# A change to a kernel

A Trainium2 kernel in Tile. Each change is traced through the code before it is run; then its result is given, and at the end why.

## The inputs

From the reference program:

~~~python
D_MODEL = 1024
BATCH = 1
SEQ = 2048
DEPTH = 2
N_MIXERS = 2
N_A_LAYERS = (DEPTH + 1) // 2
N_B_LAYERS = DEPTH // 2
BRANCH = D_MODEL
CONFORMER_K = 31
SHORT_K = 3
ALPHA = (2.0 * DEPTH) ** 0.25
BETA = (8.0 * DEPTH) ** -0.25
LN_EPS = 1e-5
kernel_name = "hybrid_conformer_shortconv_deepnorm_adaln"
_drawn_inputs = setup_inputs
def setup_inputs(seed: int = 0) -> dict:
    key = jax.random.key(seed)
    ks = jax.random.split(key, 20)
    d, e = D_MODEL, BRANCH
    f32 = jnp.float32
    nrm = lambda k, shape, s: jax.random.normal(k, shape, f32) * s
    return {
        "x": nrm(ks[0], (BATCH, SEQ, d), 1.0),
        "c": nrm(ks[1], (BATCH, d), 1.0),
        "ada_w": nrm(ks[2], (DEPTH, d, 3 * d), 0.5 * d ** -0.5),
        "ada_b": nrm(ks[3], (DEPTH, 3 * d), 0.01),
        "a_w_in": nrm(ks[4], (N_A_LAYERS, d, 3 * e), d ** -0.5),
        "a_b_in": nrm(ks[5], (N_A_LAYERS, 3 * e), 0.01),
        "a_conv_w": nrm(ks[6], (N_A_LAYERS, CONFORMER_K, e), CONFORMER_K ** -0.5),
        "a_conv_b": nrm(ks[7], (N_A_LAYERS, e), 0.01),
        "a_ln_g": 1.0 + nrm(ks[8], (N_A_LAYERS, e), 0.02),
        "a_ln_b": nrm(ks[9], (N_A_LAYERS, e), 0.01),
        "a_w_out": nrm(ks[10], (N_A_LAYERS, e, d), BETA * e ** -0.5),
        "a_b_out": nrm(ks[11], (N_A_LAYERS, d), 0.01),
        "b_w_in": nrm(ks[12], (N_B_LAYERS, d, 4 * e), d ** -0.5),
        "b_conv_w": nrm(ks[13], (N_B_LAYERS, SHORT_K, e), SHORT_K ** -0.5),
        "b_w_out": nrm(ks[14], (N_B_LAYERS, e, d), BETA * e ** -0.5),
        "post_ln_g": 1.0 + nrm(ks[15], (DEPTH, d), 0.02),
        "post_ln_b": nrm(ks[16], (DEPTH, d), 0.01),
    }
def setup_inputs(seed=0):
    import zlib
    import numpy as np
    out = dict(_drawn_inputs(seed))
    spreads = {}
    factors = {'ada_b': 8.0,
     'a_b_in': 8.0,
     'a_conv_b': 8.0,
     'a_ln_g': 8.0,
     'a_ln_b': 8.0,
     'a_b_out': 8.0,
     'post_ln_b': 4.099}
    for name, (base, spread) in spreads.items():
        noise = np.random.default_rng([zlib.crc32(name.encode()), seed]).standard_normal(out[name].shape)
        drawn = base * np.exp(spread * noise) if base else spread * noise
        out[name] = __import__('jax').numpy.asarray(drawn.astype(out[name].dtype))
    for name, factor in factors.items():
        out[name] = (out[name] * factor).astype(out[name].dtype)
    return out
~~~

## The kernel

This version passes the check below. Parts that the changes do not touch are left out, as marked.

~~~python
from collections import deque
from contextlib import ExitStack
import concourse.bass as bass
import concourse.tile as tile
from concourse import mybir
from concourse.masks import make_identity
from concourse._compat import with_exitstack
F32 = mybir.dt.float32
F32R = mybir.dt.float32r
AF = mybir.ActivationFunctionType
ALU = mybir.AluOpType
PSUM = bass.MemoryType.PSUM
DRAM = bass.MemoryType.DRAM
P = 128
D = 1024
S = 2048
K = D // P
KH = K // 2
T = 512
NT = T // P
NQ = S // T
KA = 31
KB = 3
HA = KA // 2
DEPTH = 2
# ... lines 26 to 34 stand in the diff
def hybrid_trunk(ctx, tc, x, c, ada_w, ada_b, a_w_in, a_b_in, a_conv_w, a_conv_b,
                 a_ln_g, a_ln_b, a_w_out, a_b_out, b_w_in, b_conv_w, b_w_out,
                 post_ln_g, post_ln_b, out):
    nc = tc.nc
    pool = lambda name, bufs=1, **kw: ctx.enter_context(tc.tile_pool(name=name, bufs=bufs, **kw))
    const = pool("const")
    dram = pool("dram", space=DRAM)
    sb = pool("sb")
    psum = pool("psum", space=PSUM)
    def st(tag, shape, name, dtype=F32):
        return sb.tile(shape, dtype, tag=tag, bufs=BUFS[tag], name=name)
    def bank(tag, name):
        return psum.tile([P, T], F32, tag=tag, bufs=BANKS[tag], name=name)
    chains = {}
    def load(dst, src, chain="w"):
        with ExitStack() as order:
            for key in {"w", chain}:
                if key in chains:
                    order.enter_context(tc.issue_after(chains[key]))
# ... lines 54 to 59 stand in the diff
    def transpose(*args):
        return tc.keep_in_program_order(nc.tensor.transpose(*args))
    clock = [0]
# ... lines 63 to 71 stand in the diff
        waiting[:] = [w for w in waiting if w[0] > clock[0]]
        for job in due:
            job()
    ident = const.tile([P, P], F32, name="ident")
    make_identity(nc, ident)
    ones = const.tile([P, P], F32, name="ones")
    nc.vector.memset(ones, 1.0)
# ... lines 79 to 82 left out
    col = {}
    cols = lambda v: v.rearrange("(j p) -> j p", p=P)
    first = [("c", cols(c[0]), K),
             ("ada_b0", cols(ada_b[0]), 3 * K)]
    second = [("ada_b1", cols(ada_b[1]), 3 * K),
# ... lines 88 to 91 left out
              ("wb", b_conv_w[0].rearrange("k (j p) -> (k j) p", p=P), KB * K)]
    wa = a_conv_w[0].rearrange("k (j p) -> (k j) p", p=P)
    half = KA * K // 2
    def place_columns(ct, g):
        o = 0
# ... lines 97 to 109 stand in the diff
            ct = const.tile([P, n], F32, name=f"cols{gi}")
        nc.vector.tensor_copy(ct, pt[:, :n])
        place_columns(ct, g)
    second_columns = const.tile([P, sum(r[2] for r in second)], F32, name="second_columns")
    place_columns(second_columns, second)
    load_columns(0, first)
    cond = const.tile([P, K], F32, name="cond")
# ... lines 117 to 126 stand in the diff
    h_dram = [dt_([P, 2, HA + S // 2], f"h_dram{e}") for e in range(K)]
    z_dram = dt_([NQ, K, P, T], "z_dram")
    acc_dram = dt_([NQ, K, P, T], "acc_dram")
    cc_dram = dt_([NQ, K, P, T], "cc_dram")
    x1_dram = dt_([NQ, NT, P, D], "x1_dram")
    gb_dram = dt_([2, P, T], "gb_dram")
# ... lines 133 to 141 stand in the diff
    def split(src, hi, lo, eng=None):
        nc.scalar.copy(hi, src)
        (eng or nc.gpsimd).tensor_tensor(lo, src, hi.bitcast(F32), op=ALU.subtract)
    def u_tile(src, name, eng=None):
        hi = st("u", [P, T], name + "h", F32R)
        lo = st("u", [P, T], name + "l", F32R)
# ... lines 148 to 168 stand in the diff
            U["b21"].append(u_tile(fs[1], name + "b21"))
    def u_second(U, f0, f1, name):
        (b11, b21), (b12, b22) = f0, f1
        tt = lambda o, a, b: nc.vector.tensor_tensor(o, a, b, op=ALU.subtract)
        with urgent():
            tt(b11, b12, b11)
# ... lines 175 to 186 stand in the diff
        def __init__(self, w, key, c0, c1, sc, U, before, after):
            self.w, self.key, self.c0, self.c1, self.sc = w, key, c0, c1, sc
            self.U, self.before, self.after = U, before, after
# ... lines 190 to 196 stand in the diff
            while p not in self.parts:
                next(self.gen)
            return self.parts[p]
        def make(self):
            if self.key in kept:
                for n, p in enumerate(PARTS):
                    wt = st("w", [P, 2, KH, P], f"w{self.name}_{p}", F32R)
                    load(wt.bitcast(F32), kept[self.key][n])
                    self.parts[p] = wt
                    yield
                return
            keep = kept[self.key] = dt_([7, P, 2, KH, P], f"kept{self.name}")
            raws = []
            for j, c in enumerate((self.c0, self.c1)):
                raw = st("raw", [P, K, P], f"raw{self.name}_{j}")
# ... lines 212 to 221 stand in the diff
                    src = a12
                elif p == 5:
                    tt(s, a21, a22, op=ALU.add)
# ... lines 225 to 239 stand in the diff
        BLOCK = {1: "b11", 2: "b21", 3: "b22", 4: "t4", 5: "t1", 6: "t2", 7: "t3"}
# ... lines 241 to 247 stand in the diff
            start, stop = first and i == 0, i == KH - 1
            matmul(ps, wt[:, 0, i], uh, start=start, stop=False,
                             skip_group_check=not first)
            matmul(ps, wt[:, 0, i], ul, start=False, stop=False,
                             skip_group_check=not first)
            matmul(ps, wt[:, 1, i], uh, start=False, stop=stop,
                             skip_group_check=not first)
        def evacuate(self, p):
            t, bk = self.t, self.banks
            scale, bias0, bias1 = self.before
# ... lines 258 to 266 stand in the diff
                else:
                    nc.vector.scalar_tensor_tensor(out=t[key], in0=bk[b], scalar=scale, in1=t[key],
                                                   op0=ALU.mult, op1=ALU.add)
            with urgent():
                if p == 1:
                    snap("c11", "x", scale, bias0)
# ... lines 273 to 282 left out
                elif p == 7:
                    add("c22", "x", 1.0)
                    self.after(self, "c22")
                else:
                    self.after(self, "c21")
    def product(pair, p, ks=range(KH)):
        for i in ks:
            pair.mm(p, i)
            if i == KH - 1:
# ... lines 292 to 302 stand in the diff
    ab0 = const.tile([P, 2, K], F32, name="ab0")
    nc.vector.tensor_copy(ab0[:, 0], col["ada_b0"][:, :K])
# ... lines 305 to 323 stand in the diff
                                        ab0[:, m, 2 * i:2 * i + 2], op=ALU.add)
    sh1 = const.tile([P, K], F32, name="sh1")
    sc1 = const.tile([P, K], F32, name="sc1")
    def ada_sum(l, m, h, res):
        o = m * D + h * T
        acc = res[l, m, h] = st("uf", [P, T], f"ada{l}_{m}_{h}")
        for kk in range(0, K, 2):
            raw = st("raw", [P, 2, T], f"adaw{l}_{m}_{h}_{kk}")
            load(raw, ada_w[l, kk * P:(kk + 2) * P, o:o + T].rearrange("(j p) n -> p j n", p=P),
                 "back")
            for j in range(2):
                nc.scalar.activation(raw[:, j], raw[:, j], AF.Identity,
                                     scale=cond[:, kk + j:kk + j + 1])
            if kk == 0:
                nc.gpsimd.tensor_tensor(acc, raw[:, 0], raw[:, 1], op=ALU.add)
            else:
                for j in range(2):
                    nc.gpsimd.tensor_tensor(acc, acc, raw[:, j], op=ALU.add)
            yield
    def modulation_b(m, h, acc):
        mod = (sh1, sc1)[m]
        pm = bank("tp", f"pmb{m}_{h}")
# ... lines 346 to 351 left out
    def fold_gate(l, h, w_out, acc, bias=None):
        sl = slice(h * T, (h + 1) * T)
        grow = st("uf", [P, T], f"grow{l}_{h}")
        load(grow, ada_b[l:l + 1, 2 * D + h * T:2 * D + (h + 1) * T].broadcast_to([P, T]), "back")
        pg = bank("tp", f"pg{l}_{h}")
        matmul(pg, ones, acc, start=True, stop=True)
        nc.vector.tensor_tensor(grow, pg, grow, op=ALU.add)
        nc.gpsimd.tensor_scalar(grow, grow, 1.0 / ALPHA, None, op0=ALU.mult)
        if bias is not None:
# ... lines 361 to 374 stand in the diff
    stats = {}
    carry = const.tile([P, K], F32, name="carry")
    nc.gpsimd.memset(carry, 0.0)
    negb = const.tile([P, K], F32, name="negb")
    def conv_a(e, sc):
        R = HA + 1
        tiles = {}
        even = lambda r: tiles["h"][:, 0, r:r + T]
        odd = lambda r: tiles["h"][:, 1, r + 1:r + 1 + T]
        both = lambda r: tiles["xs"][:, r:r + T]
        name = f"{sc}_{e}"
        def mac(out, src, w, acc, op=ALU.add):
# ... lines 387 to 400 left out
            xs = tiles["xs"] = st("xs", [P, HA + T], f"xs{name}")
# ... lines 402 to 438 left out
        order = [odds.popleft(), odds.popleft()]
# ... lines 440 to 454 left out
    held = [False]
    def statistics(e, q, acc):
# ... lines 457 to 462 left out
        pt = bank("tp", f"pl{q}_{e}")
        for t in range(NT):
            transpose(pt[:, t * P:(t + 1) * P], acc[:, t * P:(t + 1) * P], ident)
        with urgent():
            for t in range(NT):
                nc.vector.bn_stats(stats[q][:, t, e, :], pt[:, t * P:(t + 1) * P])
    def conv_steps(n):
        for _ in range(min(n, len(todo))):
            todo.popleft()()
    w_in_a, w_in_b = a_w_in[0], b_w_in[0]
    half_b = const.tile([P, 2, K], F32, name="half_b")
# ... lines 474 to 492 stand in the diff
        return after
    def after_zz(e, sc):
        def after(pair, key):
            t = pair.t
# ... lines 497 to 507 stand in the diff
        res = []
        for e in range(K):
            res.append(Pair(w_in_a, ("a", e), e * P, D + e * P, sc, U,
                            (0.5, half_b[:, 0, e:e + 1], None), after_ag(e, sc)))
            if e % 2:
                f = e - 1
                res.append(Pair(w_in_a, ("z", f), 2 * D + f * P, 2 * D + e * P, sc, U,
                                (1.0, bias(2, f), bias(2, e)), after_zz(f, sc)))
# ... lines 516 to 521 stand in the diff
        with urgent():
            for t in range(NT):
                nc.vector.bn_aggr(mv[:, :, t], stats[q][:, t])
            nc.gpsimd.tensor_scalar(sb_[:, 1], mv[:, 1], EPS, None, op0=ALU.add)
            nc.gpsimd.tensor_tensor(sb_[:, 0], sb_[:, 1], mhalf.broadcast_to([P, NT]), op=ALU.pow)
            nc.vector.scalar_tensor_tensor(out=sb_[:, 1], in0=mv[:, 0], scalar=-1.0, in1=sb_[:, 0],
                                           op0=ALU.mult, op1=ALU.mult)
        rows = []
        for i in range(2):
            pt = bank("tp", f"pb{q}_{i}")
# ... lines 532 to 537 left out
        for e in range(K):
            v = st("uf", [P, T], f"v{q}_{e}")
            load(v, acc_dram[q, e], "n")
            zz = st("uf", [P, T], f"zz{q}_{e}")
            load(zz, z_dram[q, e], "n")
            with urgent():
                nc.vector.tensor_tensor(v, rows[0], v, op=ALU.mult)
                nc.vector.tensor_tensor(v, rows[1], v, op=ALU.add)
                nc.scalar.activation(v, v, AF.Silu, scale=col["ln_g"][:, e:e + 1],
# ... lines 547 to 552 stand in the diff
        for e in range(K):
            v = st("uf", [P, T], f"vb{q}_{e}")
            load(v, cc_dram[q, e], "n")
            with urgent():
                gs.append(u_tile(v, f"gb{q}_{e}", nc.vector if e % 2 else nc.gpsimd))
    def row_tiles(name, src):
# ... lines 559 to 564 left out
    def out_rows(q, l):
        wide = lambda ap: (lambda h: ap[:, h * T:(h + 1) * T].broadcast_to([P, T]))
        rows = [row_tiles(f"g{l}_{q}", wide(post_ln_g[l:l + 1, :])),
                row_tiles(f"b{l}_{q}", wide(post_ln_b[l:l + 1, :]))]
        if l == 0:
            rows.append(row_tiles(f"gb{q}", lambda h: gb_dram[h]))
        return rows
    def mixer_out(q, l, gs, rows, fs=None):
# ... lines 573 to 575 left out
        src, dst = ((ends[0], mid), (mid, ends[1]))[l]
        rts, s6s, late_ = {}, [], deque()
        def residual(t, h):
# ... lines 579 to 583 left out
            if h == 0:
                s6s.append(const.tile([P, 2, 6], F32, tag="s6o", bufs=5, name=f"s6{l}_{q}_{t}"))
        def finish(t, rs, mv):
            eng = nc.gpsimd if l == 0 else nc.vector
            nb = const.tile([P, 1], F32, tag="nb", bufs=6, name=f"nb{l}_{q}_{t}")
            nc.vector.scalar_tensor_tensor(out=nb, in0=mv[:, 0:1], scalar=-1.0, in1=rs,
                                           op0=ALU.mult, op1=ALU.mult)
            for h in range(2):
                r = rts[t, h]
                eng = nc.gpsimd if (t + h) % 2 else nc.vector
                nc.scalar.activation(r, r, AF.Identity, scale=rs, bias=nb)
                eng.tensor_tensor(r, r, g[h], op=ALU.mult)
# ... lines 596 to 602 stand in the diff
                for j in range(4):
                    transpose(pt[:, j * P:(j + 1) * P], rts[t, h][:, j * P:(j + 1) * P], ident)
                with urgent():
                    for j in range(4):
                        k = h * 4 + j
                        nc.scalar.activation(fs[k][:, t * P:(t + 1) * P],
                                             pt[:, j * P:(j + 1) * P], AF.Identity,
                                             scale=sc1[:, k:k + 1], bias=sh1[:, k:k + 1])
# ... lines 611 to 625 left out
        for h in range(2):
# ... lines 627 to 631 left out
            for group in ks:
# ... lines 633 to 635 left out
                for t in range(NT):
# ... lines 637 to 644 left out
                    if len(group) > 1:
                        yield
                if h == 0 and group[0] >= 4:
                    residual(group[0] - 4, 1)
                if len(group) == 1:
# ... lines 650 to 656 stand in the diff
            for hf in range(2):
                nc.gpsimd.tensor_copy(hbs[hf][:, :1], halo_b[:, hf, e:e + 1])
                nc.gpsimd.tensor_copy(halo_b[:, hf, e:e + 1], hbs[hf][:, T:T + 1])
            for hf in range(2):
                views = [hbs[hf][:, 1:1 + T], hbs[1 - hf][:, hf:hf + T], hbs[hf][:, :T]]
                cc = cc_tiles[e, sc, hf] = st("ta", [P, T + 1], f"cc{pair.name}_{hf}")[:, :T]
                nc.scalar.activation(cc, views[0], AF.Identity, scale=wbc(2))
# ... lines 664 to 669 stand in the diff
                hb = t["hb1"] = st("ta", [P, T + 1], f"hb1{pair.name}")
                nc.gpsimd.tensor_tensor(hb[:, 1:], t["c12"], t["c22"], op=ALU.mult)
            elif key == "c21":
                hb = st("ta", [P, T + 1], f"hb0{pair.name}")
                nc.vector.tensor_tensor(hb[:, 1:], pair.banks["x"], t["c11"], op=ALU.mult)
                conv(pair, (hb, t["hb1"]))
        return after
    def after_zb(e, sc):
        def after(pair, key):
# ... lines 679 to 691 stand in the diff
            if key == "c22":
                gate(1, t["c22"], nc.gpsimd)
            if key == "c21":
                gate(0, pair.banks["x"], nc.vector)
                done(0)
            if key in ("c12", "c22") and {"c12", "c22"} <= seen:
                done(1)
        return after
    def pairs_b(sc, U):
        res = []
        for e in range(K):
            res.append(Pair(w_in_b, ("c", e), D + e * P, 2 * D + e * P, sc, U,
                            (1.0, None, None), after_cv(e, sc)))
            res.append(Pair(w_in_b, ("b", e), 3 * D + e * P, e * P, sc, U,
                            (1.0, None, None), after_zb(e, sc)))
        return res
    US = {(l, sc): {n: [] for n in UN} for l in range(2) for sc in range(2)}
    col1 = lambda t: (lambda k: t[:, k:k + 1])
    gs = {(l, q): [] for l in range(2) for q in range(NQ)}
    wanted = deque((e, sc) for sc in range(2) for e in range(K))
    def queue_convs():
        while wanted and all(wanted[0] + (hf,) in windows for hf in range(2)):
            conv_a(*wanted.popleft())
    def u_parts(U, f0, f1, name):
        u_first(U, f0, name)
# ... lines 717 to 755 stand in the diff
    def background_b():
        res = {}
        for h in range(2):
            for _ in ada_sum(1, 2, h, res):
                yield
                yield
        for h in range(2):
            for _ in fold_gate(1, h, b_w_out[0], res[1, 2, h]):
# ... lines 764 to 786 stand in the diff
    def begin_out(q, l, rows):
        if l == 0:
            fu[q] = [st("u", [P, T], f"ub{q}_{k}") for k in range(K)]
        outs[l, q] = mixer_out(q, l, gs[l, q], rows, fu.get(q))
        next(outs[l, q])
    def wait(n, gen):
        for _ in range(n):
            yield
        yield from gen
    def run_out(l, q, *beside):
        for _ in outs[l, q]:
            tick(RATE["o"], *beside)
        for gen in beside:
            for _ in gen:
                pass
    def join_first(sc):
        for i in range(KH):
# ... lines 804 to 866 stand in the diff
def kernel(**inputs):
    import numpy as _np
    import concourse.bacc as _bacc
    import concourse.tile as _tile
    from concourse import mybir as _mybir
    from concourse.bass_utils import run_bass_kernel_spmd as _run
    nc = _bacc.Bacc("TRN2", target_bir_lowering=False, num_devices=1)
    arrays, args = {}, []
    for name in _INS:
# ... lines 876 to 879 left out
        args.append(nc.dram_tensor(f"in_{name}_dram", a.shape, _mybir.dt.from_np(a.dtype),
                                   kind="ExternalInput").ap())
    args.append(nc.dram_tensor("out_0_dram", (S, D), F32, kind="ExternalOutput").ap())
# ... lines 883 to 886 left out
~~~

## The check

Each version is built for the chip and then run in the instruction-level simulator with its race detector on. The run must end, and the outputs must be finite and agree with the reference within bounds. A version can fail by a data race, a semaphore race, a deadlock, NaN or inf, wrong values, a read of memory that it has not written, or a refusal by the build. The simulator fills memory that was never written with NaN and refuses most reads of bytes that still belong to an earlier tile. Tile gives a tile its slot at its first write; tiles of one tag take their slots in the order in which the code first writes them, while other ready work may be reordered; a deadlock over slots is found when the kernel is built.

## Change 1, to the kernel above

~~~diff
--- before.py
+++ after.py
@@ -26,9 +26,9 @@
 ALPHA = (2.0 * DEPTH) ** 0.25
 EPS = 1e-5
 BOOST = 100000
-BUFS = dict(u=56, raw=4, s=1, w=5, ta=8, hin=2, xs=1, pt=1, acc=3, tv=2, uf=6)
+BUFS = dict(u=56, raw=4, s=1, w=5, ta=8, hin=1, xk=2, xs=1, pt=1, acc=3, tv=2, uf=6)
 BANKS = dict(mm=4, tp=2, conv=2)
-RATE = dict(a=3, b=3, o=1)
+RATE = dict(a=3.2, b=3.4, o=1)
 LAG = 8
 LEAD = 3
 @with_exitstack
@@ -54,6 +54,19 @@
             chains[chain] = nc.sync.dma_start(dst, src).ins
     def store(dst, src):
         nc.sync.dma_start(dst, src)
+    late = []
+    def store_late(dst, src, then=None):
+        late.append((dst, src, then))
+    def flush(after=None):
+        with ExitStack() as order:
+            if after is not None:
+                order.enter_context(tc.issue_after(after.ins))
+            for dst, src, _ in late:
+                nc.scalar.dma_start(dst, src)
+        for *_, then in late:
+            if then is not None:
+                then()
+        late.clear()
     urgent = lambda: tc.high_priority(offset=BOOST)
     def matmul(*args, **kw):
         return tc.keep_in_program_order(nc.tensor.matmul(*args, **kw))
@@ -63,9 +76,12 @@
     waiting = []
     def defer(ticks, job):
         waiting.append((clock[0] + ticks, job))
+    due_taps = [0.0]
     def tick(taps, *gens):
         clock[0] += 1
-        conv_steps(taps)
+        due_taps[0] += taps
+        conv_steps(int(due_taps[0]))
+        due_taps[0] -= int(due_taps[0])
         for gen in gens:
             next(gen, None)
         due = [job for at, job in waiting if at <= clock[0]]
@@ -97,13 +113,17 @@
         for key, ap, m in g:
             col[key] = ct[:, o:o + m]
             o += m
-    def load_columns(gi, g, ct=None):
-        n = sum(r[2] for r in g)
-        rt = st("uf", [P, P], f"rt{gi}")
+    rows_in = {}
+    def load_rows(gi, g):
+        rt = st("acc", [P, P], f"rt{gi}")
         o = 0
         for key, ap, m in g:
             load(rt[o:o + m, :], ap)
             o += m
+        return rt
+    def load_columns(gi, g, ct=None):
+        n = sum(r[2] for r in g)
+        rt = rows_in.pop(gi) if gi in rows_in else load_rows(gi, g)
         pt = bank("conv", f"ptc{gi}")
         transpose(pt[:, :n], rt[:n, :], ident[:n, :n])
         if ct is None:
@@ -117,10 +137,12 @@
     nc.scalar.activation(cond, col["c"], AF.Silu)
     w1 = const.tile([P, KA, K], F32, name="w1")
     w2 = const.tile([P, HA + 1, K], F32, name="w2")
+    taps_1 = [("wa0", wa[:half], half)]
+    taps_2 = [("wa1", wa[half:], KA * K - half)]
     def tap_tables():
         flat = w1.rearrange("p k e -> p (k e)")
-        load_columns(2, [("wa0", wa[:half], half)], flat[:, :half])
-        load_columns(3, [("wa1", wa[half:], KA * K - half)], flat[:, half:])
+        load_columns(2, taps_1, flat[:, :half])
+        load_columns(3, taps_2, flat[:, half:])
         nc.vector.tensor_copy(w2[:, 0], w1[:, 0])
         nc.vector.tensor_tensor(w2[:, 1:], w1[:, 2::2], w1[:, 1::2], op=ALU.add)
     dt_ = lambda shape, name: dram.tile(shape, F32, name=name)
@@ -133,9 +155,10 @@
     w_dram = [dt_([2, K, P, 2, T], f"w_dram{l}") for l in range(2)]
     zero = const.tile([P, HA], F32, name="zero")
     nc.gpsimd.memset(zero, 0.0)
-    for e in range(K):
-        for hf in range(2):
-            store(h_dram[e][:, hf, :HA], zero)
+    def zero_windows():
+        for e in range(K):
+            for hf in range(2):
+                store(h_dram[e][:, hf, :HA], zero)
     quarters = lambda ap: ap.rearrange("(s m two) d -> s two m d", s=2, two=2)
     def rows_of(ap, q, t):
         return quarters(ap)[q // 2, q % 2][t * P:(t + 1) * P]
@@ -148,21 +171,19 @@
         split(src, hi, lo, eng)
         return hi, lo
     UN = ("b11", "b21", "t1", "t2", "b22", "t3", "t4")
-    def u_half(src, sc, hf, i, su, bu, name):
-        xk = st("raw", [P, NT, 2, P], f"xk{name}{hf}_{i}")
-        load(xk, quarters(src)[sc, hf][:, 2 * i * P:(2 * i + 2) * P]
-             .rearrange("(t p) (b j) -> p t b j", p=P, b=2), "u")
-        fs = []
-        for b in range(2):
-            k = 2 * i + b
-            pt = bank("tp", f"ptx{name}{hf}_{k}")
-            for t in range(NT):
-                transpose(pt[:, t * P:(t + 1) * P], xk[:, t, b, :], ident)
-            f = st("uf", [P, T], f"uf{name}{hf}_{k}")
-            with urgent():
-                nc.scalar.activation(f, pt, AF.Identity, scale=su(k), bias=bu(k))
-            fs.append(f)
-        return fs
+    def u_columns(xk, hf, k, su, bu, name):
+        pt = bank("tp", f"ptx{name}{hf}_{k}")
+        for t in range(NT):
+            transpose(pt[:, t * P:(t + 1) * P], xk[:, t], ident)
+        f = st("uf", [P, T], f"uf{name}{hf}_{k}")
+        with urgent():
+            nc.scalar.activation(f, pt, AF.Identity, scale=su(k), bias=bu(k))
+        return f
+    def u_block(src, sc, hf, k, su, bu, name, tag):
+        xk = st(tag, [P, NT, P], f"xk{name}{hf}_{k}")
+        load(xk, quarters(src)[sc, hf][:, k * P:(k + 1) * P]
+             .rearrange("(t p) j -> p t j", p=P), "u")
+        return u_columns(xk, hf, k, su, bu, name)
     def u_first(U, fs, name):
         with urgent():
             U["b11"].append(u_tile(fs[0], name + "b11"))
@@ -175,12 +196,34 @@
             U["t1"].append(u_tile(b11, name + "t1", nc.vector))
             U["b22"].append(u_tile(b22, name + "b22"))
             tt(b11, b22, b11)
-            U["t2"].append(u_tile(b11, name + "t2", nc.vector))
+            U["t2"].append(u_tile(b11, name + "t2"))
             tt(b12, b22, b12)
             U["t3"].append(u_tile(b12, name + "t3"))
             t4 = st("uf", [P, T], f"{name}t4")
             tt(t4, b21, b11)
             U["t4"].append(u_tile(t4, name + "t4", nc.vector))
+    def u_stages(U, f0s, f1s, name):
+        tt = lambda o, a, b: nc.vector.tensor_tensor(o, a, b, op=ALU.subtract)
+        pairs = [(*f0, *f1) for f0, f1 in zip(f0s, f1s)]
+        eng = lambda i: nc.vector if i % 2 else nc.gpsimd
+        def add(key, i, src):
+            U[key].append(u_tile(src, f"{name}{i}{key}", eng(i)))
+        with urgent():
+            for i, (b11, b21, b12, b22) in enumerate(pairs):
+                tt(b11, b12, b11)
+                add("t1", i, b11)
+            for i, (b11, b21, b12, b22) in enumerate(pairs):
+                tt(b11, b22, b11)
+                add("t2", i, b11)
+            for i, (b11, b21, b12, b22) in enumerate(pairs):
+                tt(b12, b22, b12)
+                tt(b11, b21, b11)
+            for i, (b11, b21, b12, b22) in enumerate(pairs):
+                add("b22", i, b22)
+            for i, (b11, b21, b12, b22) in enumerate(pairs):
+                add("t3", i, b12)
+            for i, (b11, b21, b12, b22) in enumerate(pairs):
+                add("t4", i, b11)
     kept = {}
     PARTS = (1, 2, 5, 6, 3, 7, 4)
     class Pair:
@@ -190,7 +233,8 @@
             self.name = f"{key[0]}{key[1]}_{sc}"
             self.parts, self.t, self.banks = {}, {}, {}
             self.gen = None
-            self.adds = nc.gpsimd
+            self.adds = (nc.gpsimd, nc.gpsimd)
+            self.tags = dict(x="mm", y="mm", z="mm")
         def part(self, p):
             if self.gen is None:
                 self.gen = self.make()
@@ -212,10 +256,11 @@
                 load(raw, self.w[:, c:c + P].rearrange("(k p) j -> p k j", p=P))
                 raws.append(raw.rearrange("p (i b) j -> p b i j", b=2))
             a11, a12, a21, a22 = raws[0][:, 0], raws[0][:, 1], raws[1][:, 0], raws[1][:, 1]
-            s = st("s", [P, KH, P], f"s{self.name}")
-            tt = self.adds.tensor_tensor
+            tt, tt2 = (eng.tensor_tensor for eng in self.adds)
             for n, p in enumerate(PARTS):
-                src = s
+                if p == 5:
+                    s = st("s", [P, KH, P], f"s{self.name}")
+                src = s if p in (5, 6, 3) else None
                 if p == 1:
                     src = a11
                 elif p == 2:
@@ -225,15 +270,15 @@
                 elif p == 6:
                     tt(s, s, a11, op=ALU.subtract)
                 elif p == 3:
-                    tt(s, a12, s, op=ALU.subtract)
+                    tt2(s, a12, s, op=ALU.subtract)
                 elif p == 7:
-                    tt(a11, a11, a21, op=ALU.subtract)
+                    tt2(a11, a11, a21, op=ALU.subtract)
                     src = a11
                 else:
                     src = a22
                 wt = st("w", [P, 2, KH, P], f"w{self.name}_{p}", F32R)
                 split(src, wt[:, 0], wt[:, 1])
-                store(keep[n], wt.bitcast(F32))
+                store_late(keep[n], wt.bitcast(F32))
                 self.parts[p] = wt
                 yield
         BANK = {1: "x", 6: "x", 7: "x", 4: "x", 2: "y", 5: "z", 3: "z"}
@@ -241,7 +286,7 @@
         def mm(self, p, i):
             b = self.BANK[p]
             if b not in self.banks:
-                self.banks[b] = bank("mm", f"p{b}{self.name}")
+                self.banks[b] = bank(self.tags[b], f"p{b}{self.name}")
             ps, wt = self.banks[b], self.part(p)
             uh, ul = self.U[self.BLOCK[p]][i]
             first = p in (1, 2, 5)
@@ -258,9 +303,10 @@
             def snap(key, b, scale, bias):
                 t[key] = st("ta", [P, T], f"{key}{self.name}")
                 if bias is None:
-                    nc.scalar.copy(t[key], bk[b])
+                    done = nc.scalar.copy(t[key], bk[b])
                 else:
-                    nc.scalar.activation(t[key], bk[b], AF.Identity, scale=scale, bias=bias)
+                    done = nc.scalar.activation(t[key], bk[b], AF.Identity, scale=scale, bias=bias)
+                flush(done)
             def add(key, b, scale):
                 if scale == 1.0:
                     nc.vector.tensor_tensor(t[key], bk[b], t[key], op=ALU.add)
@@ -292,11 +338,12 @@
                 pair.evacuate(p)
     def order_of(n, first=0):
         seq = []
-        for p in range(first, n - 1):
-            last = p + 1 == n - 1
-            seq += [(p, 3), (p + 1, 1), (p, 7), (p + 1, 2), (p + 1, 5)]
-            seq += [(p + 1, 6), (p, 4)] if last else [(p, 4), (p + 1, 6)]
-        return seq + [(n - 1, 7), (n - 1, 3), (n - 1, 4)]
+        for p in range(first, n - 3):
+            seq += [(p, 3), (p + 1, 1), (p, 7), (p + 1, 2), (p + 1, 5), (p, 4), (p + 1, 6)]
+        c, a, b = n - 3, n - 2, n - 1
+        return seq + [(c, 3), (a, 1), (c, 7), (b, 1), (c, 4)] + [
+            (a, 2), (b, 2), (a, 5), (a, 6), (a, 3), (b, 5), (b, 6), (b, 3),
+            (a, 7), (b, 7), (a, 4), (b, 4)]
     mod0 = const.tile([P, KH, 2, 2], F32, name="mod0")
     su0 = lambda k: mod0[:, k // 2, 1, k % 2:k % 2 + 1]
     bu0 = lambda k: mod0[:, k // 2, 0, k % 2:k % 2 + 1]
@@ -305,19 +352,26 @@
     nc.vector.tensor_scalar(ab0[:, 1], col["ada_b0"][:, K:2 * K], 1.0, None, op0=ALU.add)
     def modulation_a(i):
         pm = bank("conv", f"pm{i}")
+        raws = []
+        for j in range(K):
+            raw = st("u", [P, 2, 2 * P], f"adak{i}_{j}")
+            load(raw, ada_w[0, j * P:(j + 1) * P, :2 * D].rearrange("p (m d) -> p m d", m=2)
+                 [:, :, 2 * i * P:(2 * i + 2) * P])
+            raws.append(raw)
+        acc = raws[0]
+        with urgent():
+            nc.vector.tensor_scalar(acc, acc, cond[:, :1], None, op0=ALU.mult)
+            for j in range(1, 4):
+                nc.vector.scalar_tensor_tensor(out=acc, in0=raws[j], scalar=cond[:, j:j + 1],
+                                               in1=acc, op0=ALU.mult, op1=ALU.add)
         for m in range(2):
-            raws = []
-            for jj in range(4):
-                raw = st("u", [P, 2, 2 * P], f"adak{i}_{m}_{jj}")
-                load(raw, ada_w[0, jj * 2 * P:(jj + 1) * 2 * P,
-                                m * D + 2 * i * P:m * D + (2 * i + 2) * P]
-                     .rearrange("(j p) n -> p j n", p=P))
-                raws.append(raw)
             for b in range(2):
                 o = m * 2 + b
-                for j in range(K):
-                    matmul(pm[:, o:o + 1], raws[j // 2][:, j % 2, b * P:(b + 1) * P],
-                                     cond[:, j:j + 1], start=(j == 0), stop=(j == K - 1))
+                for j in range(4, K):
+                    matmul(pm[:, o:o + 1], raws[j][:, m, b * P:(b + 1) * P],
+                           cond[:, j:j + 1], start=(j == 4), stop=False)
+                matmul(pm[:, o:o + 1], acc[:, m, b * P:(b + 1) * P], ones[:, :1],
+                       start=False, stop=True)
         with urgent():
             for m in range(2):
                 nc.vector.tensor_tensor(mod0[:, i, m], pm[:, 2 * m:2 * m + 2],
@@ -361,14 +415,14 @@
             row = st("uf", [P, T], f"gb{l}_{h}")
             load(row, bias[0:1, sl].broadcast_to([P, T]), "back")
             nc.gpsimd.tensor_tensor(row, row, grow, op=ALU.mult)
-            store(gb_dram[h], row)
+            store_late(gb_dram[h], row)
         for k in range(K):
             w = st("raw", [P, 2, T], f"wf{l}_{h}_{k}")
             load(w[:, 1], w_out[k * P:(k + 1) * P, sl], "back")
             nc.gpsimd.tensor_tensor(w[:, 1], w[:, 1], grow, op=ALU.mult)
             wr = w.bitcast(F32R)
             split(w[:, 1], wr[:, 0], wr[:, 1])
-            store(w_dram[l][h, k], w)
+            store_late(w_dram[l][h, k], w)
             yield
     todo = deque()
     ready = {}
@@ -474,19 +528,19 @@
     windows = set()
     def after_ag(e, sc):
         def window(pair, key, hf):
-            store(h_dram[e][:, hf, HA + sc * T:HA + (sc + 1) * T], pair.t[key])
-            windows.add((e, sc, hf))
+            store_late(h_dram[e][:, hf, HA + sc * T:HA + (sc + 1) * T], pair.t[key],
+                       lambda: windows.add((e, sc, hf)))
         def after(pair, key):
             t = pair.t
             hb = half_b[:, 1, e:e + 1]
             if key == "c22":
-                nc.scalar.activation(t["c22"], t["c22"], AF.Tanh, scale=0.5, bias=hb)
+                flush(nc.scalar.activation(t["c22"], t["c22"], AF.Tanh, scale=0.5, bias=hb))
                 nc.vector.scalar_tensor_tensor(out=t["c22"], in0=t["c22"], scalar=1.0, in1=t["c12"],
                                                op0=ALU.add, op1=ALU.mult)
                 window(pair, "c22", 1)
             elif key == "c21":
                 t["c21"] = st("ta", [P, T], f"c21{pair.name}")
-                nc.scalar.activation(t["c21"], pair.banks["x"], AF.Tanh, scale=0.5, bias=hb)
+                flush(nc.scalar.activation(t["c21"], pair.banks["x"], AF.Tanh, scale=0.5, bias=hb))
                 nc.vector.scalar_tensor_tensor(out=t["c21"], in0=t["c21"], scalar=1.0, in1=t["c11"],
                                                op0=ALU.add, op1=ALU.mult)
                 window(pair, "c21", 0)
@@ -497,11 +551,11 @@
             hf = int(key in ("c12", "c22"))
             if key == "c21":
                 t["c21"] = st("ta", [P, T], f"c21{pair.name}")
-                nc.scalar.activation(t["c21"], pair.banks["x"], AF.Silu,
-                                     bias=col["b_in"][:, 2 * K + e + 1:2 * K + e + 2])
+                flush(nc.scalar.activation(t["c21"], pair.banks["x"], AF.Silu,
+                                           bias=col["b_in"][:, 2 * K + e + 1:2 * K + e + 2]))
             else:
-                nc.scalar.activation(t[key], t[key], AF.Silu)
-            store(z_dram[sc * 2 + hf, e + int(key in ("c21", "c22"))], t[key])
+                flush(nc.scalar.activation(t[key], t[key], AF.Silu))
+            store_late(z_dram[sc * 2 + hf, e + int(key in ("c21", "c22"))], t[key])
         return after
     def pairs_a(sc, U):
         bias = lambda m, e: col["b_in"][:, m * K + e:m * K + e + 1]
@@ -516,6 +570,7 @@
         return res
     def a_norm(q, gs):
         assert emitted[q] == K
+        flush()
         held[0] = True
         mv = const.tile([P, 2, NT], F32, tag="mvn", bufs=2, name=f"mv{q}")
         sb_ = const.tile([P, 2, NT], F32, tag="sbn", bufs=2, name=f"sb{q}")
@@ -547,6 +602,8 @@
                                      bias=col["ln_b"][:, e:e + 1])
                 nc.vector.tensor_tensor(v, v, zz, op=ALU.mult)
                 gs.append(u_tile(v, f"ga{q}_{e}"))
+            yield
+        for n in range(6):
             yield
         held[0] = False
     def b_gate(q, gs):
@@ -596,7 +653,7 @@
                 eng.tensor_tensor(r, r, b[h], op=ALU.add)
                 store(dst(t)[:, h * T:(h + 1) * T], r)
             if l == 0:
-                defer(4 if q % 2 else 6, lambda: columns(t))
+                defer(5 if q % 2 else 9, lambda: columns(t))
         def columns(t):
             for h in range(2):
                 pt = bank("tp", f"ptx{q}_{t}_{h}")
@@ -650,7 +707,7 @@
                     yield
     halo_b = const.tile([P, 2, K], F32, name="halo_b")
     nc.gpsimd.memset(halo_b, 0.0)
-    cc_tiles = {}
+    cc_tiles, gates = {}, {}
     def after_cv(e, sc):
         wbc = lambda k: col["wb"][:, k * K + e:k * K + e + 1]
         def conv(pair, hbs):
@@ -664,6 +721,8 @@
                 for k in (1, 0):
                     nc.vector.scalar_tensor_tensor(out=cc, in0=views[2 - k], scalar=wbc(k),
                                                    in1=cc, op0=ALU.mult, op1=ALU.add)
+            for job in gates.pop((e, sc), ()):
+                job()
         def after(pair, key):
             t = pair.t
             if key == "c22":
@@ -679,13 +738,20 @@
             t = pair.t
             seen = t.setdefault("seen", set())
             seen.add(key)
+            def once_there(job):
+                if (e, sc, 1) in cc_tiles:
+                    job()
+                else:
+                    gates.setdefault((e, sc), []).append(job)
             def gate(hf, src, eng):
-                cc = cc_tiles[e, sc, hf]
-                eng.tensor_tensor(cc, src, cc, op=ALU.mult)
+                def job():
+                    cc = cc_tiles[e, sc, hf]
+                    eng.tensor_tensor(cc, src, cc, op=ALU.mult)
+                once_there(job)
             def done(hf):
-                store(cc_dram[sc * 2 + hf, e], cc_tiles[e, sc, hf])
+                once_there(lambda: store_late(cc_dram[sc * 2 + hf, e], cc_tiles[e, sc, hf]))
             if key in ("c11", "c12"):
-                nc.scalar.activation(t[key], t[key], AF.Silu)
+                flush(nc.scalar.activation(t[key], t[key], AF.Silu))
             if key == "c12":
                 gate(0, t["c11"], nc.gpsimd)
                 gate(1, t["c12"], nc.gpsimd)
@@ -717,39 +783,53 @@
         u_second(U, f0, f1, name)
     pa = [pairs_a(sc, US[0, sc]) for sc in range(2)]
     n_a = len(pa[0])
+    early = ((0, 1), (0, 2), (0, 5), (1, 1))
+    def first_products(pairs, ks):
+        for k in ks:
+            for p, r in early:
+                product(pairs[p], r, [k])
     for i in range(KH + 1):
         if i < KH:
+            if i == 2:
+                rows_in[1] = load_rows(1, second)
+            if i == 3:
+                rows_in[2] = load_rows(2, taps_1)
+                rows_in[3] = load_rows(3, taps_2)
             modulation_a(i)
-            f0 = u_half(x, 0, 0, i, su0, bu0, "ua0")
-            f1 = u_half(x, 0, 1, i, su0, bu0, "ua0")
-            u_parts(US[0, 0], f0, f1, f"ua0{i}")
+            fs = [[u_block(x, 0, hf, 2 * i + b, su0, bu0, "ua0", "ta") for b in range(2)]
+                  for hf in range(2)]
+            u_parts(US[0, 0], *fs, f"ua0{i}")
         if i == 0:
             for p in (1, 2, 5):
                 pa[0][0].part(p)
-        if i == 2:
+        if i == 3:
             load_columns(1, second, second_columns)
             nc.vector.tensor_scalar(half_b[:, 0], col["b_in"][:, :K], 0.5, None, op0=ALU.mult)
             nc.vector.tensor_scalar(half_b[:, 1], col["b_in"][:, K:2 * K], 0.5, None,
                                     op0=ALU.mult)
             nc.vector.tensor_scalar(negb, col["conv_b"], -1.0, None, op0=ALU.mult)
-        if i == 3:
+        if i == 4:
             tap_tables()
+            zero_windows()
         if i:
-            for p in (1, 2, 5):
-                product(pa[0][0], p, [i - 1])
+            first_products(pa[0], [i - 1])
+    def slowly(gen):
+        for _ in gen:
+            yield
+            yield
     def background(res):
         w = a_w_out[0]
-        yield from ada_sum(0, 2, 0, res)
-        yield from ada_sum(0, 2, 1, res)
-        yield from ada_sum(1, 0, 0, res)
+        yield from slowly(ada_sum(0, 2, 0, res))
+        yield from slowly(ada_sum(0, 2, 1, res))
+        yield from slowly(ada_sum(1, 0, 0, res))
         yield from fold_gate(0, 0, w, res[0, 2, 0], a_b_out)
-        yield from ada_sum(1, 0, 1, res)
+        yield from slowly(ada_sum(1, 0, 1, res))
         modulation_b(0, 0, res[1, 0, 0])
         yield from fold_gate(0, 1, w, res[0, 2, 1], a_b_out)
         modulation_b(0, 1, res[1, 0, 1])
-        yield from ada_sum(1, 1, 0, res)
-        yield from ada_sum(1, 1, 1, res)
-        for n in range(10):
+        yield from slowly(ada_sum(1, 1, 0, res))
+        yield from slowly(ada_sum(1, 1, 1, res))
+        for n in range(5):
             yield
         modulation_b(1, 0, res[1, 1, 0])
         modulation_b(1, 1, res[1, 1, 1])
@@ -764,23 +844,38 @@
                 yield
                 yield
                 yield
+    def second_u():
+        for i in range(KH):
+            f0, f1 = [], []
+            for b in range(2):
+                for hf, fs in ((0, f0), (1, f1)):
+                    fs.append(u_block(x, 1, hf, 2 * i + b, su0, bu0, "ua1", "xk"))
+                    if hf == 0 or b == 0:
+                        yield
+            u_parts(US[0, 1], f0, f1, f"ua1{i}")
+            yield
     back = background({})
+    late_a, late_b = n_a - 2, n_a - 1
+    moves = {(late_b, 2): 2, (late_a, 5): 2, (late_a, 6): 1, (late_a, 3): 1, (late_b, 5): 1,
+             (late_b, 6): 1, (late_b, 3): 2, (late_a, 7): 1, (late_b, 7): 1, (late_a, 4): 2,
+             (late_b, 4): 2}
     head = [(0, 6)]
-    for p, r in head + order_of(n_a):
-        l = n_a - 1
-        if p == l and r in (3, 4):
-            product(pa[1][0], 1, [0 if r == 3 else 1])
-            product(pa[1][0], 2, [0 if r == 3 else 1])
+    order_a = [at for at in head + order_of(n_a) if at not in early]
+    coming = second_u()
+    for p, r in order_a:
         product(pa[0][p], r)
-        step = {(l, 1): 0, (l, 6): 1, (l, 3): 2, (l, 4): 3}.get((p, r))
-        if step is not None:
-            f0 = u_half(x, 1, 0, step, su0, bu0, "ua1")
-            f1 = u_half(x, 1, 1, step, su0, bu0, "ua1")
-            u_parts(US[0, 1], f0, f1, f"ua1{step}")
+        for n in range(moves.get((p, r), 0)):
+            next(coming)
+        if (p, r) in ((late_b, 3), (late_a, 4)):
+            k = 0 if r == 3 else 1
+            product(pa[1][0], 1, [k])
+            product(pa[1][0], 2, [k])
         queue_convs()
-        tick(RATE["a"])
-    for r, ks in ((5, (0, 1)), (1, (2,)), (2, (2,)), (5, (2,)), (1, (3,)), (2, (3,)), (5, (3,))):
-        product(pa[1][0], r, ks)
+        tick(1 if (p, r) in moves else RATE["a"])
+    flush()
+    product(pa[1][0], 5, [0, 1])
+    product(pa[1][1], 1, [0, 1])
+    first_products(pa[1], [2, 3])
     norms = {q: a_norm(q, gs[0, q]) for q in range(NQ)}
     fu = {}
     outs = {}
@@ -804,63 +899,68 @@
             u_first(US[1, sc], fu[2 * sc][2 * i:2 * i + 2], f"ub{sc}{i}")
             yield
     def join(sc):
-        for i in range(KH):
-            f0, f1 = (fu[2 * sc + h][2 * i:2 * i + 2] for h in range(2))
-            u_second(US[1, sc], f0, f1, f"ub{sc}{i}")
+        halves = [[fu[2 * sc + h][2 * i:2 * i + 2] for i in range(KH)] for h in range(2)]
+        u_stages(US[1, sc], *halves, f"ub{sc}")
     def need(q):
         while emitted[q] < K:
             tick(4)
-    l = n_a - 1
-    for p, r in head + order_of(n_a):
-        if (p, r) == (l, 5):
-            rows = out_rows(0, 0)
-            begin_out(0, 0, rows)
-        product(pa[1][p], r)
-        queue_convs()
-        normed = p == l and r in (5, 6, 7, 3, 4) or (p, r) == (l - 1, 4)
-        tick(RATE["a"], back, *([norms[0]] if normed else ()))
-    for gen in (norms[0], back):
-        for _ in gen:
-            pass
+    def ending(pairs, order, rate, q, *beside):
+        a, b = len(pairs) - 2, len(pairs) - 1
+        gens = list(beside)
+        for p, r in order:
+            if (p, r) == (b, 5):
+                rows = out_rows(q, 0)
+            if (p, r) == (a, 6):
+                need(q)
+                gens.append(norms[q])
+            product(pairs[p], r)
+            queue_convs()
+            tick(rate, *gens)
+        for gen in gens:
+            for _ in gen:
+                pass
+        flush()
+        begin_out(q, 0, rows)
+        return rows
+    rows = ending(pa[1], order_a, RATE["a"], 0, back)
     need(1)
     run_out(0, 0, wait(3, norms[1]))
     begin_out(1, 0, rows)
     run_out(0, 1, wait(7, join_first(0)))
-    pb = pairs_b(0, US[1, 0])
-    n_b = len(pb)
-    start = [(0, 1), (0, 2), (1, 1), (1, 2), (0, 5), (0, 6), (0, 3), (0, 7), (1, 5), (0, 4), (1, 6)]
-    for pair in pb[n_b // 2:]:
-        pair.adds = nc.vector
-    back = background_b()
-    for n, (p, r) in enumerate(start + order_of(n_b, 1)):
-        if n == 4:
-            join(0)
-        product(pb[p], r)
-        tick(RATE["b"], *([back] if n > 8 else ()))
-    for _ in back:
-        pass
-    need(2)
-    begin_out(0, 1, out_rows(0, 1))
-    b_gate(0, gs[1, 0])
-    run_out(1, 0, wait(3, norms[2]))
+    start = [(0, 1), (0, 2), (1, 1), (1, 2), (2, 1), (2, 2), (0, 5), (0, 6), (0, 3), (0, 7),
+             (1, 5), (0, 4), (1, 6)]
+    pb = [pairs_b(sc, US[1, sc]) for sc in range(2)]
+    n_b = len(pb[0])
+    order_b = start + [at for at in order_of(n_b, 1) if at not in start]
+    for sc in range(2):
+        pb[sc][2].tags["y"] = "tp"
+    def with_join(sc, order):
+        for n, at in enumerate(order):
+            if n == 5:
+                join(sc)
+            yield at
+    for pair in pb[0]:
+        pair.adds = (nc.vector, nc.gpsimd)
+    rows = ending(pb[0], with_join(0, order_b), RATE["b"], 2)
     need(3)
-    rows = out_rows(2, 0)
-    begin_out(2, 0, rows)
     run_out(0, 2, wait(3, norms[3]))
     begin_out(3, 0, rows)
-    b_gate(1, gs[1, 1])
     run_out(0, 3, wait(7, join_first(1)))
-    begin_out(1, 1, out_rows(1, 1))
-    run_out(1, 1)
-    join(1)
-    pb = pairs_b(1, US[1, 1])
-    for p, r in start + order_of(n_b, 1):
-        product(pb[p], r)
-        tick(0)
-    rows = out_rows(2, 1)
-    for q in (2, 3):
+    back = background_b()
+    for n, (p, r) in enumerate(with_join(1, order_b)):
+        if (p, r) == (n_b - 1, 5):
+            rows = out_rows(0, 1)
+        if (p, r) == (n_b - 1, 6):
+            for _ in back:
+                pass
+            b_gate(0, gs[1, 0])
+        product(pb[1][p], r)
+        tick(0, *([back] if n > 8 else ()))
+    flush()
+    for q in range(NQ):
         begin_out(q, 1, rows)
-        b_gate(q, gs[1, q])
+        if q:
+            b_gate(q, gs[1, q])
         run_out(1, q)
 _INS = ["x", "c", "ada_w", "ada_b", "a_w_in", "a_b_in", "a_conv_w", "a_conv_b", "a_ln_g", "a_ln_b",
         "a_w_out", "a_b_out", "b_w_in", "b_conv_w", "b_w_out", "post_ln_g", "post_ln_b"]
~~~

### Trace

1. The hunks in order.
 - BUFS: `hin` 2 to 1, new `xk=2`. RATE becomes fractional.
 - `store_late`/`flush` move stores to the scalar queue; `tick` accumulates fractional taps.
 - Column rows move from tag `uf` to `acc`, loaded ahead through `rows_in`. `zero_windows` is delayed.
 - `u_half` becomes `u_block` with [P,NT,P] tiles (tags `ta`, `xk`). `u_stages` is new.
 - Pair: `adds` is a pair of engines, `tags` picks PSUM tags, and `s` is allocated at part 5.
 - `order_of` gets a new ending. `modulation_a` folds four row blocks on VectorE.
 - Stores in fold_gate, windows, z and cc become late. `a_norm` flushes; delays change; `gates` defers B gating.
 - The first A phase opens pair 1 early. `second_u`, `ending` and `with_join` are new. B's `start` opens pair 2 before pair 0's part 5.

2. Space. `xk` adds 2 × 4 × 128 × 4 = 4096 bytes per partition. One `hin` slot goes; its reads `tiles["h"][:, 1, r + 1:r + 1 + T]` cover two halves of at least 527 floats, so at least 4216 bytes are returned. `rt` is 512 bytes inside an `acc` slot. No growth follows.

3. `acc` at the start: rt0 is read by `load_columns(0, first)` and released. rt1 comes at i=2, rt2 and rt3 at i=3: three live tiles, `acc=3`. rt1 is consumed at i=3, the others at i=4. Each `rows_in` name is filled before its pop.

4. `u` at i=3: each i leaves seven hi/lo pairs, 14 tiles, so 42 are live. `modulation_a(3)` adds 8, making 50. They are released after its matmuls, and 14 more make 56 = `u=56`. It fits.

5. `modulation_a` accumulation. For each o, `start=(j == 4)` opens the group and the `ones` matmul stops it. Does the next o's start harm column o? The Trainium skill's PSUM page says `first_mm` clears bits and not data, over the whole bank. Each o finishes its four matmuls plus the `acc` matmul before the next opens, so no cleared column is accumulated again. `acc` holds blocks 0 to 3 scaled by `cond`, and `ones[:, :1]` sums its partitions: the same total as before.

6. Early products in A. `early` is (0,1), (0,2), (0,5), (1,1). Banks x0, y0, z0, x1 fill `mm=4`. Weights w0_1, w0_2, w0_5, w1_1 and then w0_6 fill `w=5`. Raws: two for pair 0 and two for pair 1 fill `raw=4`. The x blocks no longer use `raw`. The next pair's raws come at (2,1), after (0,4) in the order. `s` for pair 1 comes at (1,5), after (0,3), its predecessor's last use. This holds.

7. The end of A: `[(c, 3), (a, 1), (c, 7), (b, 1), (c, 4)]`. Here (b,1) asks for two raws while c and a own four. Raw 0 of c holds a11 and a12; its last access is part 7's split, emitted before (b,1). So b's raw 0 gets its slot, and part 1 reads only `a11`, raw 0 of b. Raw 1 of c holds a21 and a22 and is needed at (c,4), after b's part 1. The load of b's raw 1 waits, yet w_b_1 does not depend on it, so w_b_1 and then w_c_4 can be written and c's raw 1 is freed. No cycle closes here. It works only because (c,7) stands before (b,1).

8. B's start, the same question. `start = [(0, 1), (0, 2), (1, 1), (1, 2), (2, 1), (2, 2), (0, 5), (0, 6), (0, 3), (0, 7), ...`. For `pb[0]`, keys are ("c", e) and ("b", e). `kept` is filled only inside `make`, and the A phases put ("a", e) and ("z", f) there. So the kept branch is not taken and `raw = st("raw", [P, K, P], ...)` runs twice per pair.
 - (0,1): raw0_0 and raw0_1, then w0_1. Then w0_2, which needs no new raw.
 - (1,1): raw1_0 and raw1_1, then w1_1, then w1_2. Four raw slots are taken.
 - (2,1): raw2_0 is the fifth tile of a tag with `raw=4`.

9. Which raw may be free by then? Pair 0 still has its part 5, `tt(s, a21, a22, op=ALU.add)`; part 6, `tt(s, s, a11, ...)`; part 3, `tt2(s, a12, s, ...)`; part 7, `tt2(a11, a11, a21, ...)` with its split; and part 4 from a22. Raw0_0 is released only after part 7's split and raw0_1 only after part 4. Pair 1 has used only parts 1 and 2 and holds both of its raws as well. No slot can free before w0_7 is written.

10. Can pair 0's later parts run ahead of (2,1)? Every part writes a fresh tile: `wt = st("w", [P, 2, KH, P], ...)`, `split(src, wt[:, 0], wt[:, 1])`. The code's write order for tag `w` is w0_1, w0_2, w1_1, w1_2, w2_1, w2_2, w0_5, w0_6, w0_3, w0_7. Tiles of one tag are first written in that order.
 - w0_7 must follow w2_1.
 - w2_1 reads a11 of raw2_0.
 - raw2_0 needs a raw slot.
 - The earliest slot comes from raw0_0, after w0_7's split.
 This is a cycle. Reordering other ready work does not break it, and free `w` slots do not help. Matmul program order also keeps (2,1) before (0,5).

11. Does a changed line open the cycle? `s` is now taken at part 5, which removes a similar conflict on `s=1`, but not the one on `raw`. `pb[0][2].tags["y"] = "tp"` relieves PSUM only. `with_join` only inserts `join` at n=5. The old start had only (0,1), (0,2), (1,1), (1,2) before (0,5): exactly four raws. For `pb[1]` the parts come from `kept` and use no raws, so the cycle belongs to the first B phase alone.

12. The other places. `windows.add` runs in flush after its DMA is emitted, so `queue_convs` cannot emit the load before the store. `a_norm` flushes before reading `z_dram`, and the closing `flush()` of `ending` precedes `begin_out`, whose folded weights are in `w_dram`. In `after_zb`, `once_there` queues gate jobs before done jobs, and `conv` pops them in order once both cc tiles exist. No earlier fault is seen there.

13. Weighing: the raw/w cycle at (2,1) of `pb[0]` does not depend on timing. It is a slot deadlock that the build should find before any value is computed. The space total does not grow, so a refusal for space is less likely. The forecast is a deadlock.

Verdict before the run: it deadlocks (chance of passing: 6 in 100).

### Result

The version deadlocked.

~~~text
DeadlockException: Deadlock detected!
Tile h1_5_7307 (needed by I-7308, InstDMACopy from kernel.py::445) is waiting for a slot of tag 'hin' of pool 'sb' (bufs=1); all of that tag's slots are held by h1_4_6926.
Tile pt1_5_7536 (needed by I-7537, InstTensorCopy from kernel.py::463) is waiting for a slot of tag 'pt' of pool 'sb' (bufs=1); all of that tag's slots are held by pt1_4_7155.
Tile pcb1_4_6929 (needed by I-6930, InstActivation from kernel.py::448) is waiting for a slot of tag 'conv' of pool 'psum' (bufs=2); all of that tag's slots are held by pca1_3_6574, pcd1_3_6810.
Tile rawc1_0_0_6431 (needed by I-6432, InstDMACopy from kernel.py::54) is waiting for a slot of tag 'raw' of pool 'sb' (bufs=4); all of that tag's slots are held by rawb0_0_0_6344, rawb0_0_1_6346, rawc0_0_0_6258, rawc0_0_1_6260.
Tile sb0_0_6690 (needed by I-6691, InstTensorTensor from kernel.py::269) is waiting for a slot of tag 's' of pool 'sb' (bufs=1); all of that tag's slots are held by sc0_0_6591.
Tile acc11_3_6922 (needed by I-6923, InstTensorCopy from kernel.py::485) is waiting for a slot of tag 'acc' of pool 'sb' (bufs=3); all of that tag's slots are held by acc01_2_6253, acc01_3_6806, acc11_2_6455.
Tile ub03t4l_6552 (needed by I-6554, InstTensorTensor from kernel.py::167) is waiting for a slot of tag 'u' of pool 'sb' (bufs=56); all of that tag's slots are held by ub00b11h_6009, ub00b11l_6010, ub00b21h_6013, ub00b21l_6014, ub00b22h_6507, ub00b22l_6508, ub00t1h_6460, ub00t1l_6461, ub00t2h_6480, ub00t2l_6481, ub00t3h_6523, ub00t3l_6524, ub00t4h_6539, ub00t4l_6540, ub01b11h_6054, ub01b11l_6055, ub01b21h_6058, ub01b21l_6059, ub01b22h_6511, ub01b22l_6512, ub01t1h_6465, ub01t1l_6466, ub01t2h_6485, ub01t2l_6486, ub01t3h_6527, ub01t3l_6528, ub01t4h_6543, ub01t4l_6544, ub02b11h_6077, ub02b11l_6078 [cut]
If the tiles on a line above must be live at the same time, raise bufs= for their tag or give some of them another tag.
[cut]
~~~

## Trying a fix

Steps 8 to 10 found the `raw` cycle: `rawc1_0_0` waits behind pairs 0 and 1. The message's `u` line is a second, independent deadlock. `US` ends with 7 x 4 x 2 = 56 tiles, all of `u=56`. `tt(b11, b21, b11)` leaves the last t4 source in an `fu` tile, so before `ub03t4l` there are 55 split tiles plus that source. The held list is cut, but this count needs 57. A repair must open pair 2 later only in the phase that fills raws, and place one t4 source in `uf`. `join` then precedes product 5; one tick replaces it, to keep as many ticks for `defer(5)` as before. `defer(9)` may, depending on left-out lines, outlast `wait(7, ...)`; both waits become 9.

~~~diff
--- before.py
+++ after.py
@@ -218,5 +218,6 @@
             for i, (b11, b21, b12, b22) in enumerate(pairs):
                 tt(b12, b22, b12)
-                tt(b11, b21, b11)
+                t4 = st("uf", [P, T], f"{name}t4") if i == KH - 1 else b11
+                tt(t4, b21, b11)
             for i, (b11, b21, b12, b22) in enumerate(pairs):
                 add("b22", i, b22)
@@ -224,5 +225,5 @@
                 add("t3", i, b12)
             for i, (b11, b21, b12, b22) in enumerate(pairs):
-                add("t4", i, b11)
+                add("t4", i, t4 if i == KH - 1 else b11)
     kept = {}
     PARTS = (1, 2, 5, 6, 3, 7, 4)
@@ -927,5 +928,5 @@
     run_out(0, 0, wait(3, norms[1]))
     begin_out(1, 0, rows)
-    run_out(0, 1, wait(7, join_first(0)))
+    run_out(0, 1, wait(9, join_first(0)))
     start = [(0, 1), (0, 2), (1, 1), (1, 2), (2, 1), (2, 2), (0, 5), (0, 6), (0, 3), (0, 7),
              (1, 5), (0, 4), (1, 6)]
@@ -937,14 +938,17 @@
     def with_join(sc, order):
         for n, at in enumerate(order):
-            if n == 5:
+            if n == 4 + sc:
+                if sc == 0:
+                    tick(0)
                 join(sc)
             yield at
     for pair in pb[0]:
         pair.adds = (nc.vector, nc.gpsimd)
-    rows = ending(pb[0], with_join(0, order_b), RATE["b"], 2)
+    first_b = [at for at in start if at[0] < 2] + order_of(n_b, 1)
+    rows = ending(pb[0], with_join(0, first_b), RATE["b"], 2)
     need(3)
     run_out(0, 2, wait(3, norms[3]))
     begin_out(3, 0, rows)
-    run_out(0, 3, wait(7, join_first(1)))
+    run_out(0, 3, wait(9, join_first(1)))
     back = background_b()
     for n, (p, r) in enumerate(with_join(1, order_b)):
~~~

Pair 2 of the first B phase now follows (0, 4), so at most four raws are live. The last t4 split peaks at 56 `u` tiles, and one `uf` slot of six is taken while no norm runs. The extra tick preserves five ticks before the first join. No pool grows. The main risk is a fault hidden behind this one, in the late stores, the row tiles of `ending` or the second B phase, where left-out lines decide the slots. Chance of passing: 62 in 100.

The patched version passed the check.

The run confirms that the combined patch builds and passes in the simulator; it was not run on a chip. It cures both cycles but gives up opening pair 2 before part 5 in the first B phase, and keeps it in the second. Taking a pair's second block at part 5 in `make` could have kept it, so opening pair 2 later is one repair and not, as the plan's "must" has it, the only one. No run tested the extra `tick(0)` or the `wait(9, ...)` hunks alone; the latter rest on a guess at left-out lines.

## Why change 1 failed

Tiles of a tag take slots in written order and keep them until their last use; this comes from the check's text and the message. A wait for a slot closes a cycle when every slot's release needs a write that cannot come before the waiting tile is written. Before the change the old `start` opened only two pairs before part 5, so both blocks of each fitted.

The second fault has its own rule: a split needs its source until the low part has been written, so a source in the same tag counts beside the results. The old `u_second` kept t4 in a `uf` tile, outside that count. The other waits shown (`hin`, `pt`, `conv`, `acc`, `s`) are likely followers, since the patched version leaves their buffer counts alone and passes.

On a chip. The build stops while the instructions are being ordered, so no program exists and nothing reaches a chip.

The trace in hindsight. Steps 8 to 10 decided it and hold. The trace is incomplete: step 1 lists `u_stages` as new, but no later step counts its tiles, and step 11 treats `with_join` only as placing `join` at n=5. The second cycle was missed. Step 11 is also wrong that taking `s` at part 5 removes a conflict on `s=1`: a tile gets its slot at its first write, and the first write of `s` was at part 5 before the change too. The message bears out step 7 as well: the `raw` slots are held by pairs of the first B phase, so the failing build had got past the A ending with `(c, 7)` before `(b, 1)`. The patched version leaves that ending and the raw loads of `make` as they were, and it passes. The deciding steps rested on no left-out lines; the `hin` tile of step 2 and the window load of step 12 are made in lines that are not printed.

To carry over. When a schedule opens another pair early, or a temporary is replaced by writing in place into a source tile, count that tag's live tiles at each allocation, including a source that is still being read. Then check whether the release of every slot needs a write that must itself come after the waiting tile. A release that needs some later tile is harmless where that tile can be written without the waiting one, as in step 7.
